# A change to a kernel

A Trainium2 kernel in raw Bass. Each change is traced through the code before it is run; then its result is given, and at the end why.

## The inputs

From the reference program:

~~~python
D_MODEL = 1024
BATCH = 1
SEQ = 256
DEPTH = 2
HEAD_DIM = 64
N_HEADS_TOTAL = D_MODEL // HEAD_DIM
N_SB_HEADS = N_HEADS_TOTAL // 4
DIL_GROUPS = ((128, 1), (512, 4), (2048, 16))
N_DIL_GROUPS = len(DIL_GROUPS)
HEADS_PER_GROUP = (N_HEADS_TOTAL - N_SB_HEADS) // N_DIL_GROUPS
N_DIL_HEADS = HEADS_PER_GROUP * N_DIL_GROUPS
D_DIL = N_DIL_HEADS * HEAD_DIM
D_DIL_OUT = HEADS_PER_GROUP * HEAD_DIM
D_SB = N_SB_HEADS * HEAD_DIM
D_IN = 3 * D_DIL + 3 * D_SB + 2 * D_MODEL
D_FF = 128 * ((8 * D_MODEL // 3 + 127) // 128)
ROPE_THETA = 500000.0
ROPE_DIM = HEAD_DIM // 4
Q_BLOCK = 128
RMS_EPS = 1e-6
ROPE_THETA_2 = 10000.0
NORM_EPS = 1e-6
NEG = -1e30
BRANCH_W = D_MODEL // 2
N_BRANCH = 4
NSA_HEADS = BRANCH_W // HEAD_DIM
NSA_KV = 2
NSA_R = NSA_HEADS // NSA_KV
CMP_LEN = 32
CMP_STRIDE = 16
CMP_HIDDEN = 256
SEL_LEN = 64
SEL_TOPK = 16
NSA_WINDOW = 512
SEL_Q_CHUNK = 32
FORCE_BONUS = 1e3
SWA_HEADS = BRANCH_W // HEAD_DIM
SWA_KV = 2
SWA_R = SWA_HEADS // SWA_KV
def setup_inputs(seed=0):
    out = dict(first_inputs(seed))
    for name, value in second_inputs(seed + 1).items():
        if name != "x":
            out[name + "_2"] = value
    return out
def setup_inputs(seed=0):
    import zlib
    import numpy as np
    out = dict(_drawn_inputs(seed))
    spreads = {}
    factors = {'swa_sinks_2': 5.754, 'conv_b_2': 4.17, 'conv_ln_b_2': 8.0, 'ffn_conv_b_2': 4.95}
    for name, (base, spread) in spreads.items():
        noise = np.random.default_rng([zlib.crc32(name.encode()), seed]).standard_normal(out[name].shape)
        drawn = base * np.exp(spread * noise) if base else spread * noise
        out[name] = jnp.asarray(drawn.astype(out[name].dtype))
    for name, factor in factors.items():
        out[name] = (out[name] * factor).astype(out[name].dtype)
    return out
~~~

## The kernel

This version passes the check below. Parts that the changes do not touch are left out, as marked.

~~~python
import numpy as np
import concourse.bass as bass
from concourse import mybir
from contextlib import ExitStack
F32 = mybir.dt.float32
F32R = mybir.dt.float32r
ALU = mybir.AluOpType
ACT = mybir.ActivationFunctionType
AX = mybir.AxisListType
P = 128
SEQ = 256
TT = SEQ // P
D = 1024
KC = D // P
DH = 64
FF = 2816
DEPTH = 2
EPS = 1e-6
BIG = 1e30
QSCALE = DH ** -0.5
ARENA = 12656
UNIT = 2048
UC = UNIT // KC
RING = 3
PAIRS = FF // UC
HALF = D // 2
# ... lines 27 to 39 left out
SWA_JOBS = NSA_H // 2
# ... lines 41 to 54 left out
BRC = 4
PAR_TILES = (16, 104, 96, 124, 124, 88, 88, 88, 88)
PAR_START = tuple(sum(PAR_TILES[:i]) for i in range(len(PAR_TILES)))
PAR_COLS = sum(PAR_TILES)
C_FFN1, C_MIX, C_FFN2, C_FINAL, C_MIXPRE, C_MIXPOST, C_FFNPRE, C_FFNPOST = 0, 16, 32, 48, 56, 72, 88, 104
C_CONVB, C_LNG, C_LNB, C_POOLS, C_POS = 120, 128, 136, 144, 152
C_CONVW = PAR_START[3]
# ... lines 62 to 68 stand in the diff
JOB_AT = 13
JOBS = SWA_JOBS + NSA_H
# ... lines 71 to 77 left out
BRANCH_ORDER = (2, 3, 1, 0)
FILLS = M2_W1 + NBR * 8
# ... lines 80 to 85 stand in the diff
BLK_STEPS = 8
SC_STEPS, SC_DEN = 4, 7
# ... lines 88 to 90 left out
def col_before(table, e):
    return sum(table[x] for x in COL_NORMS[:e])
# ... lines 93 to 150 left out
    return (np.eye(P, dtype=np.float32), np.ascontiguousarray(c1, np.float32), np.ascontiguousarray(c2, np.float32))
def hybrid_network(nc, A, ident_in, c1_in, c2_in, out):
    with ExitStack() as ctx:
        def sb(name, cols, dt=F32):
            return ctx.enter_context(nc.sbuf_tensor(name, [P, cols], dt))[:, :]
        def sem(name):
            return ctx.enter_context(nc.semaphore(name))
        def sems(name, n):
            return [sem(f"{name}{i}") for i in range(n)]
# ... lines 160 to 162 left out
        raw = view(sb("raw", RING * UNIT), s=RING, n=UNIT)
        whi = view(sb("whi", RING * UNIT, F32R), s=RING, n=UNIT)
        wlo = view(sb("wlo", RING * UNIT, F32R), s=RING, n=UNIT)
# ... lines 166 to 168 left out
        hhi = view(sb("hhi", KC * SEQ, F32R), c=KC, t=SEQ)
        phase(1)
        hlo = view(sb("hlo", KC * SEQ, F32R), c=KC, t=SEQ)
# ... lines 172 to 176 left out
        brhi = view(sb("brhi", 2 * BRC * SEQ, F32R), b=2, c=BRC, t=SEQ)
        phase(5)
        brlo = view(sb("brlo", 2 * BRC * SEQ, F32R), b=2, c=BRC, t=SEQ)
# ... lines 180 to 187 left out
        col_std, col_rec, col_tmp = (sb(n, 4) for n in ("col_std", "col_rec", "col_tmp"))
# ... lines 189 to 191 left out
        ones = sb("ones", P)
        consts = sb("consts", max(C1_N, C2_N))
        zeros = sb("zeros", 512, mybir.dt.bfloat16)
        eps_col = sb("eps_col", 1)
        gates = view(sb("gates", 16 * SEQ), c=16, t=SEQ)
        arena = sb("arena", ARENA)
        ps = ctx.enter_context(nc.psum_tensor("ps", [P, 8, 512], F32))[:, :, :]
        rstd_b = rstd[:, 0:SEQ]
# ... lines 200 to 205 left out
        xtok = view(arena[:, 0:TT * D], t=TT, n=D)
# ... lines 207 to 271 left out
        diag, diag1 = (view(x, t=TT, n=P) for x in (ssum, std[:, 0:SEQ]))
# ... lines 273 to 310 left out
        def bank(b, a=0, n=512):
            return ps[:, b, a:a + n]
        def banks(b, n):
            return ps.rearrange("p b n -> p (b n)")[:, b * 512:b * 512 + n]
        def par_col(c):
            return par[:, bass.ds(c, 1)]
        raw_ready = sems("raw_ready", RING)
# ... lines 318 to 325 stand in the diff
        x_turned, par_turned, par_ready, out_turned, out_copied_0, out_copied_1 = (
# ... lines 327 to 332 stand in the diff
        acc_done = sem("acc_done")
        gate_taken, act_done, scaled_done, up_taken, hid_hi, hid_ready = (
            sem(n) for n in ("gate_taken", "act_done", "scaled_done", "up_taken", "hid_hi", "hid_ready"))
        (unit_taken, rot_done, cos_done, sin_done, rope_done, s_half, s_done, s_taken, min_done, p_done, rec_done, p_normed,
         t_done, pt_taken, pv_done, ob_hi, ob_ready, gate_on, sb_z, sb_abs, sb_exp, sb_ln, sb_step, sb_after, sb_w,
         sb_wm, sb_pv, wp_done, gated, y_done, y_hi, y_ready) = (sem("m1_" + n) for n in (
# ... lines 339 to 341 left out
        (small_in, post_step, pad_zero, conv_first, conv_gate, conv_up,
# ... lines 343 to 346 left out
         pool_hi, pool_lo, gates_on, br_done, gated2, y2_done, y2_hi, y2_ready) = (sem("m2_" + n) for n in (
# ... lines 348 to 367 left out
        OUTPUTS = {1: (1, 0), 3: (1, 2), SWA_JOBS + 3: (1, 0), SWA_JOBS + 7: (1, 2)}
# ... lines 369 to 398 left out
            return f if f < 2 else 5 if f == 2 else (f - 3) % 2
        def bank2_free(f):
# ... lines 401 to 406 stand in the diff
                sp.wait_ge(lo_ready[slot], uses)
                sp.dma_start(raw[:, slot, 0:n].rearrange("p (k c) -> p k c", k=src.shape[1]), src) \
                    .then_inc(raw_ready[slot], 16)
            def block_of(w, l, r0, k, c0, n):
                return w.rearrange("l d c -> (l d) c")[bass.ds(l * w.shape[1] + r0, k * P), bass.ds(c0, n)] \
                    .rearrange("(k p) c -> p k c", p=P)
            def cols(w, l, c0, n=UC):
# ... lines 414 to 416 left out
            def ffn(l, uses, s0, w_gate, up0, w_up, w_down):
# ... lines 418 to 420 left out
                for p in range(1, PAIRS):
                    load(2, UNIT, uses(l, s0) + p - 1, cols(w_gate, l, p * UC))
                    if (l, s0, p) == (0, 0, 1) and uses is uses1:
                        for dst, src in par_loads:
                            sp.dma_start(dst, src).then_inc(par_in, 16)
                        sp.dma_start(consts[:, 0:C1_N], c1_in).then_inc(c1_in_s, 16)
                    load(0, UNIT, uses(l, s0) + p, cols(w_up, l, up0 + p * UC))
                    load(1, UNIT, uses(l, s0) + p, rows(w_down, l, (p - 1) * UC, UC // P))
                load(2, UNIT, uses(l, s0) + PAIRS - 1, rows(w_down, l, (PAIRS - 1) * UC, UC // P))
            def out_proj(l, uses, s, w):
                r = 0
                for k in OUT_CHUNKS:
# ... lines 433 to 442 stand in the diff
                for i in range(M1_PROJ):
                    load((s0 + i) % RING, UNIT, uses1(l, s0 + i), cols(A["w_in"], l, i * UC))
                for i, w in ((M1_PROJ, "w_proj_dil"), (M1_PROJ + 1, "w_proj_sb")):
                    load((s0 + i) % RING, UNIT, uses1(l, s0 + i), rows(A[w], l, 0, UNIT // D))
                out_proj(l, uses1, s0 + M1_OUT, A["w_out"])
                ffn(l, uses1, s0 + M1_END, A["ffn2_w_gate"], 0, A["ffn2_w_up"], A["ffn2_w_down"])
# ... lines 449 to 478 left out
            for n in range(2):
                half = slice(n * D // 2, (n + 1) * D // 2)
                sp.wait_ge(out_copied_1, n + 1)
                sp.dma_start(out[0, P:SEQ, half], otok[:, 1, half]).then_inc(out_s, 16)
            sp.wait_ge(out_s, 16 * 2 * TT)
        @block.tensor
        def _(pe):
# ... lines 486 to 491 left out
            def warm(n):
                for _ in range(n):
                    pe.matmul(bank(0), zeros[:, 0:P], zeros[:, :], start=True, stop=True, skip_group_check=True)
# ... lines 495 to 502 stand in the diff
                        c = k * UC + half * P
                        last = mm3(bank(b, half * SEQ, SEQ), whi[:, slot, c:c + P], wlo[:, slot, c:c + P], hhi[:, k, :],
                                   hlo[:, k, :], k == 0 and half == 0, k == KC - 1)
                    if k == KC - 1:
                        last.then_inc(used[slot], 1)
                for k in range(KC):
                    pe.wait_ge(h_ready, h_base + k + 1)
# ... lines 510 to 543 left out
            def project_tokens(slot, c0, n, width, o):
                for t in range(TT):
                    for k in range(KC):
                        c = k * width + c0
                        tok = slice(t * P, (t + 1) * P)
                        pe.matmul(o[:, t, :], hhi[:, k, tok], whi[:, slot, c:c + n], start=(k == 0), stop=False)
                        pe.matmul(o[:, t, :], hlo[:, k, tok], whi[:, slot, c:c + n], start=False, stop=False)
                        last = pe.matmul(o[:, t, :], hhi[:, k, tok], wlo[:, slot, c:c + n], start=False,
                                         stop=(k == KC - 1))
                return last
# ... lines 554 to 560 stand in the diff
                last.then_inc(stats_done, 1)
            def ffn(uses, f, start, odd, m=None):
                fp = f * PAIRS
# ... lines 564 to 581 left out
                        last.then_inc(used[slot], 1)
                start()
                for p in range(1, PAIRS):
                    if p >= 2:
                        pe.wait_ge(gate_taken, fp + p - 1)
                    if f == 0 and p == PAR_PAIR + 2:
                        pe.wait_ge(par_ready, len(PAR_TILES))
                    column_block(2, uses(0) + p - 1, gate_bank(p, odd))
# ... lines 590 to 595 stand in the diff
                pe.wait_ge(hid_ready, fp + PAIRS)
                down(2, uses(0) + PAIRS - 1, 0, False, True)
# ... lines 598 to 605 left out
            def out_proj(uses, s, y_ready, y_before, m=None):
                kc = 0
                for n in OUT_CHUNKS:
# ... lines 609 to 623 left out
                    if not final or m is None:
                        last.then_inc(used[slot], 1)
# ... lines 626 to 635 stand in the diff
                widened(post_event(m), (diag,))
                warm(WARM_POST)
            def pre_start(m, units, hn):
# ... lines 639 to 653 left out
            for t, done in ((0, x_in_0), (1, x_in_1)):
                pe.wait_ge(done, 16)
                for c in range(KC):
                    last = pe.transpose(bank(4 + c // 2, (c % 2) * SEQ + t * P, P), xtok[:, t, c * P:(c + 1) * P], ident)
                    if t == 1:
                        last.then_inc(x_turned, 1)
                if t == 0:
                    n = PAR_TILES[0]
                    pe.wait_ge(gain_in, 16)
# ... lines 663 to 811 left out
            def mixer2(l):
                hn = 3 * DEPTH + 2 * l
# ... lines 814 to 859 left out
                def times_v(j):
                    done = sum(x < j for x in OUTPUTS)
# ... lines 862 to 870 left out
                    first, final = j < SWA_JOBS, j < SWA_JOBS or kind == 1
# ... lines 872 to 1030 left out
            for c in range(KC):
                pe.wait_ge(x_updated, KC * X_EVENTS + c + 1 - KC)
# ... lines 1033 to 1037 left out
        def _(act):
            for t, done in ((0, x_in_0), (1, x_in_1)):
                act.dma_start(xtok[:, t, :], A["x"][0, t * P:(t + 1) * P, :]).then_inc(done, 16)
            act.dma_start(parrow[0:PAR_TILES[0], 0, :], chunks("norm_ffn1")).then_inc(gain_in, 16)
            def split_hi(slot, uses, n=UNIT):
                act.wait_ge(raw_ready[slot], 16 * uses + 16)
                act.wait_ge(used[slot], uses)
# ... lines 1045 to 1051 stand in the diff
            def enter_norm(n, gain):
                for c in range(KC):
                    act.wait_ge(x_updated, KC * n + c + 1)
                    h_high(par_col(gain + c), c)
                    norm_squares(n, c)
            def column_roots(e, src, n=0):
                act.wait_ge(col_sum, col_before(COL_SUMS, e + 1))
                act.activation(col_std[:, n:n + TT], src, ACT.Sqrt, bias=eps_col).then_inc(col_root, 1)
            def keep_wide(e):
                act.wait_ge(col_wide, e + 1)
                act.activation(rstd_b, bank(3, 0, SEQ), ACT.Copy).then_inc(col_kept, 1)
            def column_norm(e, x_event, gain, split):
                for c in range(KC):
                    act.wait_ge(x_updated, KC * x_event + c + 1)
# ... lines 1066 to 1068 left out
                    act.activation(sq[:, c % 4, :], xT[:, c, :], ACT.Square).then_inc(col_sq, 1)
# ... lines 1070 to 1075 left out
            def final_norm(split):
                act.wait_ge(fold_ready, 1)
                column_norm(0, 3 * DEPTH, fold, split)
                column_roots(0, bank(2, 0, 2 * TT).rearrange("p (t n) -> p t n", n=2)[:, :, 0])
                act.wait_ge(col_step, 3)
# ... lines 1081 to 1087 stand in the diff
                if n == 0:
                    first_norm()
# ... lines 1090 to 1096 stand in the diff
                    act.activation(act_out, gate_sb, ACT.Silu).then_inc(act_done, 1)
                def hidden_hi(p, buf):
                    act.wait_ge(up_taken, fp + p + 1)
                    act.activation(hidhi[:, buf, :, :], hidf, ACT.Copy).then_inc(hid_hi, 1)
                activate(0)
                split_hi(0, uses(0) + 1)
                hidden_hi(0, 0)
                for it in range(0, (PAIRS - 1) // 2):
                    for j in range(2):
                        p = it * 2 + (j + 1)
                        split_hi(1, uses(0) + p)
                        activate(p)
                        split_hi(2, uses(0) + p)
                        split_hi(0, uses(0) + p + 1)
                        hidden_hi(p, (j + 1) % 2)
                        if f == 0 and p == PAR_PAIR:
                            turned_par()
# ... lines 1114 to 1144 stand in the diff
                    s = s0 + i + 2
                    n = D if i + 2 in (M1_OUT, M1_OUT + 1) else UNIT
                    split_hi(s % RING, uses1(l, s), n)
                def probabilities(n):
                    pair, t = job1_of(n)
                    act.wait_ge(min_done, l * M1_JOBS + n + 1)
                    for i in range(2):
                        x = s1_of(pair, t)[:, i, :]
                        act.activation(x, x, ACT.Exp, bias=mn1[:, pair, t, i:i + 1], scale=-1.0,
                                       accum_out=den1[:, pair, t, i:i + 1]).then_inc(p_done, 1)
                def normalize(n):
                    pair, t = job1_of(n)
                    act.wait_ge(rec_done, l * M1_JOBS + n + 1)
                    for i in range(2):
                        x = s1_of(pair, t)[:, i, :]
                        act.activation(x, x, ACT.Copy, scale=rec1[:, pair, t, i:i + 1]).then_inc(p_normed, 1)
                def turned(n):
                    act.wait_ge(t_done, l * M1_TURNS + n + 1)
                    if n:
                        act.wait_ge(pv_done, l * M1_TURNS + n)
# ... lines 1165 to 1185 stand in the diff
                    for g in SB_GATES.get(i, ()):
                        gate_unit(l, g)
                    if i == SB_AT + 1:
# ... lines 1189 to 1191 left out
                        act.activation(sb_a, sb_a, ACT.Exp, scale=-1.0).then_inc(sb_exp, 1)
                        act.wait_ge(sb_exp, l + 1)
                        act.activation(sb_a, sb_a, ACT.Ln, bias=1.0).then_inc(sb_ln, 1)
                next_split(M1_PROJ)
                gate_unit(l, M1_PROJ - 1)
                for c in range(KC):
# ... lines 1198 to 1200 left out
                    act.activation(hhi[:, c, :], mixed1[:, c, :], ACT.Copy, scale=0.5).then_inc(y_hi, 1)
                for i in range(M1_PROJ + 2, M1_END):
                    next_split(i)
            def gate_unit(l, i):
                act.wait_ge(unit_taken, l * M1_PROJ + i + 1)
                part = gates[:, 2 * (i - M1_GATE):2 * (i - M1_GATE) + 2, :]
                act.activation(part, part, ACT.Tanh, scale=0.5).then_inc(gate_on, 1)
# ... lines 1208 to 1222 left out
            def ffn_conv(uses, l):
# ... lines 1224 to 1226 left out
                def last_tap(p, w):
                    act.wait_ge((gate_taken, up_taken)[w], fp + p + 1)
                    act.wait_ge(scaled_done, fp + p)
                    for c in range(2):
                        ch = C_FCONV + l * (4 * FCH) + w * (FCH // 2) + p * 2 + c
                        act.activation(conv2[:, w, c, :], pad2[:, w, c, 2:], ACT.Identity, scale=par_col(ch + 2 * FCH),
                                       bias=par_col(ch + 3 * FCH)).then_inc(conv_first, 1)
# ... lines 1234 to 1266 left out
            def mixer2(l):
                def next_split(i):
                    n = {M2_AG: KC * 24, M2_OUT: D, M2_OUT + 1: D}.get(i + 2, UNIT)
                    split_hi((i + 2) % RING, uses2(l, i + 2), n)
                def probabilities(j):
                    n = l * JOBS + j
                    b = j % 2
                    act.wait_ge(mn2_step, mn_steps(l, j + 1))
                    for i in range(2):
                        for t, part in ((0, slice(0, P)), (1, slice(P, 3 * P))):
                            x = s2[:, b, i, part]
                            act.activation(x, x, ACT.Exp, bias=mn2[:, b, t, i:i + 1], scale=-1.0,
                                           accum_out=den2[:, b, t, i:i + 1]).then_inc(p2_done, 1)
                    if j < SWA_JOBS:
                        act.activation(es[:, b, :, :], dsk[:, b, :, :], ACT.Exp).then_inc(p2_done, 1)
                def normalize(j):
                    act.wait_ge(rec2_done, rec_steps(l, j + 1))
                    for i in range(2):
                        for t, part in ((0, slice(0, P)), (1, slice(P, 3 * P))):
                            x = s2[:, j % 2, i, part]
                            act.activation(x, x, ACT.Copy, scale=rec2[:, j % 2, t, i:i + 1]).then_inc(p2_normed, 1)
# ... lines 1288 to 1309 left out
                for i in range(M2_OUT):
# ... lines 1311 to 1344 left out
                    if i == POOL_AT + 1:
                        act.wait_ge(pool_mm, l + 1)
                        for g in range(4):
                            act.activation(brhi[:, 0, g, :], bank(5 + g // 2, (g % 2) * SEQ, SEQ), ACT.Copy,
                                           scale=par_col(C_POOLS + BRC * l + g)).then_inc(pool_hi, 1)
# ... lines 1350 to 1370 left out
                    if i == LN_AT + 5:
                        act.wait_ge(ln_step, l * 3 + 2)
                        for c in range(BRC):
                            act.activation(silu_out[:, c, :], conv_acc[:, c, :], ACT.Silu, scale=par_col(C_LNG + BRC * l + c),
                                           bias=par_col(C_LNB + BRC * l + c)).then_inc(silu_done, 1)
# ... lines 1376 to 1393 left out
            for n in range(2):
                half = slice(n * D // 2, (n + 1) * D // 2)
                act.wait_ge(out_turned, n + 1)
                act.activation(otok[:, 0, half], bank(n), ACT.Copy).then_inc(out_copied_0, 1)
# ... lines 1398 to 1401 left out
        def _(pool):
            pool.memset(zeros, 0.0).then_inc(setup_done, 1)
            pool.memset(ones, 1.0 / D).then_inc(setup_done, 1)
            pool.memset(eps_col, EPS).then_inc(setup_done, 1)
            pool.memset(neg_ones, -1.0).then_inc(setup_done, 1)
            pool.memset(zero_col, 0.0).then_inc(setup_done, 1)
            def sum_squares(n):
                for c in range(1, KC):
                    pool.wait_ge(sq_ready, KC * n + c + 1)
                    if c > 1:
                        pool.wait_ge(ssum_step, n * (KC - 1) + c - 1)
                    pool.tensor_tensor(ssum, sq[:, 0, :] if c == 1 else ssum, sq[:, c % 4, :], ALU.add) \
# ... lines 1414 to 1427 stand in the diff
                ffn(2 * l + 1, 3 * l + 2)
            def zero(dst, done):
                column = zero_col.unsqueeze(2).broadcast_to(dst.shape)
                pool.tensor_tensor(dst, column, column, ALU.add).then_inc(done, 1)
            def ffn_conv(l):
                fp = (2 * DEPTH + l) * PAIRS
                pool.wait_ge(h_ready, KC * (3 * DEPTH + 2 + 2 * l))
# ... lines 1435 to 1441 left out
            def mixer2(l):
                pool.wait_ge(h_ready, KC * (3 * DEPTH + 1 + 2 * l))
# ... lines 1444 to 1450 left out
        def _(dve):
            def split_lo(slot, uses, n=UNIT):
                dve.wait_ge(hi_ready[slot], uses + 1)
                dve.tensor_tensor(wlo[:, slot, 0:n], raw[:, slot, 0:n], whi[:, slot, 0:n].bitcast(F32), ALU.subtract) \
                    .then_inc(lo_ready[slot], 1)
            def h_lo(hn, gain, c):
                dve.wait_ge(h_hi, KC * hn + c + 1)
# ... lines 1458 to 1466 stand in the diff
                else:
                    dve.wait_ge(used[done_slot], done_uses + 1)
                dve.scalar_tensor_tensor(xT[:, c, :], bank(4 + c // 2, (c % 2) * SEQ, SEQ), scale, xT[:, c, :],
                                         ALU.mult, ALU.add).then_inc(x_updated, 1)
            def ffn(uses, f, n):
# ... lines 1472 to 1485 left out
                def hidden_lo(p, buf):
                    dve.wait_ge(hid_hi, fp + p + 1)
                    dve.tensor_tensor(hidlo[:, buf, :, :], hidf.rearrange("p (c t) -> p c t", c=2),
                                      hidhi[:, buf, :, :].bitcast(F32), ALU.subtract).then_inc(hid_ready, 1)
# ... lines 1490 to 1503 left out
            def update_and_norm(a, slot, u, scale, hn, gain):
                for c in range(KC + 1):
                    if c < KC:
                        update(a, slot, u, scale, c)
                    if c >= 1:
                        h_lo(hn, gain, c - 1)
            def gains(at):
                return par[:, at:at + KC]
            def first_norm():
                def take(b):
# ... lines 1514 to 1538 stand in the diff
                return e + (4 if e else 0)
            def widen(rec, dst):
                return dve.scalar_tensor_tensor(dst, ident_two, float(D), rec.unsqueeze(2).broadcast_to([P, TT, P]), ALU.mult, ALU.mult)
            def column_rstd(e, rec):
                dve.wait_ge(col_root, roots_before(e) + 1)
                dve.reciprocal(rec, col_std[:, 0:TT]).then_inc(col_step, 1)
                dve.wait_ge(col_step, steps_before(e) + 1)
                widen(rec, diag).then_inc(col_diag, 1)
            def final_rstd():
                first, second, both = col_rec[:, 0:TT], col_rec[:, TT:2 * TT], rstd[:, SEQ:SEQ + TT]
                dve.wait_ge(col_root, 1)
                dve.reciprocal(first, col_std[:, 0:TT]).then_inc(col_step, 1)
                dve.wait_ge(col_step, 1)
                dve.tensor_tensor(col_tmp[:, 0:TT], bank(2, 0, 2 * TT).rearrange("p (t n) -> p t n", n=2)[:, :, 1], first, ALU.mult).then_inc(col_step, 1)
                dve.wait_ge(col_step, 2)
                dve.tensor_tensor(col_tmp[:, 0:TT], col_tmp[:, 0:TT], first, ALU.mult).then_inc(col_step, 1)
                widen(first, diag1)
                dve.wait_ge(col_root, 2)
                dve.reciprocal(second, col_std[:, TT:2 * TT]).then_inc(col_step, 1)
                dve.wait_ge(col_step, 4)
                dve.tensor_tensor(both, first, second, ALU.mult).then_inc(col_step, 1)
                dve.wait_ge(col_step, 5)
                widen(both, diag).then_inc(col_diag, 1)
                dve.wait_ge(col_kept, 1)
            def final_update(c):
                dve.scalar_tensor_tensor(xT[:, c, :], xT[:, c, :], par_col(C_FINAL + c), bank(3, SEQ, SEQ), ALU.mult, ALU.mult) \
                    .then_inc(x_updated, 1)
# ... lines 1566 to 1570 left out
            def mixer1(l):
                s0 = FFN_UNITS
                def next_split(i):
                    s = s0 + i + 2
                    n = D if i + 2 in (M1_OUT, M1_OUT + 1) else UNIT
                    split_lo(s % RING, uses1(l, s), n)
                def done(i):
                    dve.wait_ge(used[(s0 + i) % RING], uses1(l, s0 + i) + 1)
                def take(i):
                    done(i)
                    out2 = bank(bank1_of(i)).rearrange("p (c t) -> p c t", c=2)
                    if i < M1_V or M1_SBQ <= i <= M1_SBK:
                        c = 2 * i if i < M1_V else 2 * (i - 3)
                        scale = QSCALE if i < M1_K or i == M1_SBQ else 1.0
                        dve.scalar_tensor_tensor(qk[:, c:c + 2, :], out2, scale, rstd_over(2), ALU.mult, ALU.mult) \
                            .then_inc(unit_taken, 1)
                    elif i < M1_GATE:
                        c = (i - M1_V) * UC if i < M1_SBQ else (M1_SBQ - M1_V) * UC
                        dve.tensor_tensor(vtok[:, :, c:c + UC], out2,
                                          rstd[:, SEQ:SEQ + TT].unsqueeze(2).broadcast_to([P, TT, UC]), ALU.mult) \
                            .then_inc(unit_taken, 1)
                    else:
                        c = 2 * (i - M1_GATE)
                        dve.tensor_tensor(gates[:, c:c + 2, :], out2, rstd_over(2), ALU.mult).then_inc(unit_taken, 1)
# ... lines 1595 to 1605 left out
                def softmax(n):
                    pair, t = job1_of(n)
                    x = s1_of(pair, t)
                    if t:
                        src = banks(2, 2 * NG * SEQ).rearrange("p (i n) -> p i n", i=2)
                        mask = mask1.unsqueeze(1).broadcast_to([P, 2, NG * SEQ])
                    else:
                        src = ps[:, 2:4, 0:NG * P]
                        mask = mask0.unsqueeze(1).broadcast_to([P, 2, NG * P])
                    dve.wait_ge(s_done, l * M1_JOBS + n + 1)
                    dve.scalar_tensor_tensor(x, src, -1.0, mask, ALU.mult, ALU.add).then_inc(s_taken, 1)
                    dve.wait_ge(s_taken, l * M1_JOBS + n + 1)
                    dve.tensor_reduce(mn1[:, pair, t, :], x, AX.X, ALU.min).then_inc(min_done, 1)
                def denominators(n):
                    pair, t = job1_of(n)
                    dve.wait_ge(p_done, (l * M1_JOBS + n + 1) * 2)
                    dve.reciprocal(rec1[:, pair, t, :], den1[:, pair, t, :]).then_inc(rec_done, 1)
                def masked(dst, src):
                    for a, m, w in ((0, past0, SEQ), (SBH * SEQ, past1, P)):
                        d, s = (x[:, a:a + SBH * w].rearrange("p (h t) -> p h t", h=SBH) for x in (dst, src))
# ... lines 1626 to 1636 stand in the diff
                        dve.wait_ge(sb_step, l * SB_STEPS + 1)
                        masked(sb_a, sb_b)
                        dve.wait_ge(sb_step, l * SB_STEPS + 3)
                        dve.tensor_tensor(sb_b, banks(2, SBN), sb_b, ALU.subtract).then_inc(sb_step, 1)
# ... lines 1641 to 1654 stand in the diff
                                          brhi[:, 0, 2:4, :].bitcast(F32), ALU.subtract).then_inc(ob_ready, 1)
# ... lines 1656 to 1663 stand in the diff
                def y_lo(c):
                    dve.wait_ge(y_hi, l * KC + c + 1)
                    dve.scalar_tensor_tensor(hlo[:, c, :], mixed1[:, c, :], 0.5, hhi[:, c, :].bitcast(F32), ALU.mult,
                                             ALU.subtract).then_inc(y_ready, 1)
# ... lines 1668 to 1718 left out
            def ffn_conv(uses, l):
# ... lines 1720 to 1724 left out
                def take(p, w, slot, u):
                    dve.wait_ge(used[slot], u + 1)
                    dve.wait_ge(conv_first, (cp + p) * 4)
                    dve.wait_ge((conv_gate, conv_up)[w], (cp + p) * 4)
                    b = 1 if w else gate_bank(p, 2)
                    dve.tensor_tensor(pad2[:, w, :, 2:], bank(b).rearrange("p (c t) -> p c t", c=2), rstd_over(2), ALU.mult) \
                        .then_inc((gate_taken, up_taken)[w], 1)
                def taps(p, w):
                    done = (conv_gate, conv_up)[w]
# ... lines 1734 to 1776 left out
            def mixer2(l):
                two = lambda x: x.rearrange("p (c t) -> p c t", c=2)
                rstd_t = rstd[:, SEQ:SEQ + TT]
                def next_split(i):
                    n = {M2_AG: KC * 24, M2_OUT: D, M2_OUT + 1: D}.get(i + 2, UNIT)
                    split_lo((i + 2) % RING, uses2(l, i + 2), n)
                def done(i):
                    dve.wait_ge(used[i % RING], uses2(l, i) + 1)
                def take(i):
# ... lines 1786 to 1798 left out
                    scale = None
                    if i < M2_CONV:
                        dst, scale = qa[:, 2 * i:2 * i + 2, :], QSCALE
# ... lines 1802 to 1811 left out
                    elif M2_DQ <= i < M2_POOL:
                        c = 2 * (i - M2_DQ)
                        dst, scale = dqr[:, c:c + 2, :], QSCALE
# ... lines 1815 to 1860 left out
                def softmax(j):
                    n = l * JOBS + j
                    b = j % 2
                    dve.wait_ge(s2_done, n + 1)
                    if j >= 2:
                        dve.wait_ge(t2_done, n - 1)
                    dve.scalar_tensor_tensor(s2[:, b, :, :], ps[:, 2:4, 0:3 * P], -1.0, window if j < SWA_JOBS else causal,
                                             ALU.mult, ALU.add).then_inc(s2_taken, 1)
                    dve.wait_ge(s2_taken, n + 1)
                    m = mn_steps(l, j)
                    dve.tensor_reduce(mn2[:, b, 0, :], s2[:, b, :, 0:P], AX.X, ALU.min).then_inc(mn2_step, 1)
                    dve.tensor_reduce(mn2[:, b, 1, :], s2[:, b, :, P:], AX.X, ALU.min).then_inc(mn2_step, 1)
                    if j < SWA_JOBS:
                        dve.wait_ge(sinks_negated, l + 1)
                        sinks = neg_sinks[:, 2 * j:2 * j + 2].unsqueeze(1).broadcast_to([P, TT, 2])
                        dve.wait_ge(mn2_step, m + 2)
                        dve.tensor_tensor(mn2[:, b, :, :], mn2[:, b, :, :], sinks, ALU.min).then_inc(mn2_step, 1)
                        dve.wait_ge(mn2_step, m + 3)
                        dve.tensor_tensor(dsk[:, b, :, :], mn2[:, b, :, :], sinks, ALU.subtract).then_inc(mn2_step, 1)
                def denominators(j):
                    n = l * JOBS + j
                    b = j % 2
                    r = rec_steps(l, j)
                    if j < SWA_JOBS:
                        dve.wait_ge(p2_done, p_steps(l, j + 1))
                        dve.tensor_tensor(den2[:, b, :, :], den2[:, b, :, :], es[:, b, :, :], ALU.add).then_inc(rec2_done, 1)
                        dve.wait_ge(rec2_done, r + 1)
                        dve.reciprocal(rec2[:, b, :, :], den2[:, b, :, :]).then_inc(rec2_done, 1)
                    else:
                        c, kind = job_of(j)
                        dve.wait_ge(p2_done, p_steps(l, j + 1))
                        dve.reciprocal(rec2[:, b, :, :], den2[:, b, :, :]).then_inc(rec2_done, 1)
                        dve.wait_ge(rec2_done, r + 1)
                        gate = ga.rearrange("p t (b h) -> p t b h", b=3)[:, :, 1 + kind, 2 * c:2 * c + 2]
                        dve.tensor_tensor(rec2[:, b, :, :], rec2[:, b, :, :], gate, ALU.mult).then_inc(rec2_done, 1)
# ... lines 1896 to 2108 left out
~~~

## The check

Each version is built for the chip and then run in the instruction-level simulator with its race detector on. The run must end, and the outputs must be finite and agree with the reference within bounds. A version can fail by a data race, a semaphore race, a deadlock, NaN or inf, wrong values, a read of memory that it has not written, or a refusal by the build. The simulator fills memory that was never written with NaN and refuses most reads of bytes that still belong to an earlier tile. The race detector takes semaphore waits and drains, with what follows from them, as order. Queue order serves between TensorE's matmuls and transposes, except in the row-tile case below; on another engine it does not order a compute instruction's write after an earlier compute instruction's read, whatever the distance. It also counts as data races, when nothing orders them, two engines on one PSUM bank and 32-partition quadrant, reads included; two matmuls from different row tiles of one tiling mode into one bank and quadrant; and two Pool instructions in which different Q7 cores both read or both write the same 16 partitions, the cores being counted from each operand's start partition. A wait on an engine's compute instruction covers its earlier compute instructions. Most reads of SBUF or PSUM bytes last written under another tensor's name are refused, padding included.

## Change 1, to the kernel above

~~~diff
--- before.py
+++ after.py
@@ -62,7 +62,7 @@
 C_FCONV = PAR_START[5]
 FCH = 2 * FF // P
 SCORES_AT = {7: 0, 8: 1, 9: 2, 10: 3}
-TURNS_AT = {10: 0, 11: 1, 12: 2, 13: 3, 14: 4, 15: 5}
+TURNS_AT = {11: 0, 12: 1, 13: 2, 14: 3, 15: 4, 16: 5}
 M1_JOBS, M1_TURNS = len(SCORES_AT), len(TURNS_AT)
 SB_AT = 13
 SB_GATES = {14: (12, 13), 17: (14, 15, 16), 18: (17,), 19: (18,)}
@@ -80,6 +80,7 @@
 SB_STEPS = 5
 N_SETUP = 5
 ENTER_LAG = 3
+FIRST_LAG = 4
 WARM_START, WARM_ROOT, WARM_POST = 9, 4, 8
 PAR_PAIR = 5
 N_SMALL = 5
@@ -318,8 +319,9 @@
         hi_ready = sems("hi_ready", RING)
         lo_ready = sems("lo_ready", RING)
         used = sems("used", RING)
-        x_in_0, x_in_1, gain_in, first_in, first_hi, first_lo = (
-            sem(n) for n in ("x_in_0", "x_in_1", "gain_in", "first_in", "first_hi", "first_lo"))
+        x_in_0, x_in_1, gain_in, first_hi, first_lo = (
+            sem(n) for n in ("x_in_0", "x_in_1", "gain_in", "first_hi", "first_lo"))
+        first_in = sems("first_in", 3)
         par_in, ident_in_s, c1_in_s, c2_in_s, out_s = (sem(n) for n in ("par_in", "ident_in", "c1_in", "c2_in", "out_s"))
         fold_ready, col_sq, col_sum, col_root, col_step, col_diag, col_wide, col_kept = (
             sem(n) for n in ("fold_ready", "col_sq", "col_sum", "col_root", "col_step", "col_diag", "col_wide", "col_kept"))
@@ -327,6 +329,8 @@
             sem(n) for n in ("x_turned", "par_turned", "par_ready", "out_turned", "out_copied_0", "out_copied_1"))
         setup_done = sem("setup_done")
         x_updated = sem("x_updated")
+        first_sq, first_root, first_rec, first_diag, first_wide, first_kept = (
+            sem(n) for n in ("first_sq", "first_root", "first_rec", "first_diag", "first_wide", "first_kept"))
         h_hi, h_ready = sem("h_hi"), sem("h_ready")
         sq_ready, ssum_step, stats_done, std_done, rstd_ready = (
             sem(n) for n in ("sq_ready", "ssum_step", "stats_done", "std_done", "rstd_ready"))
@@ -401,6 +405,7 @@
             return 0 if f < 3 else f - 2 if f < 5 else f - 1
         def gate_bank(p, odd):
             return odd if p % 2 else 0
+        FIRST_PARTS = ((0, 1, first_in[0]), (1, 2, first_in[1]), (2, KC // 2, first_in[2]))
         @block.sync
         def _(sp):
             def load(slot, n, uses, src):
@@ -433,10 +438,9 @@
                     load(s % RING, k * D, uses(l, s), rows(w, l, r, k))
                     s, r = s + 1, r + k * P
             sp.dma_start(ident, ident_in).then_inc(ident_in_s, 16)
-            for n, done in ((0, first_in), (1, raw_ready[0])):
-                k = KC // 2
-                sp.dma_start(raw[:, 0, n * UNIT // 2:(n + 1) * UNIT // 2].rearrange("p (k c) -> p k c", k=k),
-                             block_of(A["ffn1_w_gate"], 0, n * HALF, k, 0, UC)).then_inc(done, 16)
+            for a, b, done in (*FIRST_PARTS, (KC // 2, KC, raw_ready[0])):
+                sp.dma_start(raw[:, 0, a * UC:b * UC].rearrange("p (k c) -> p k c", k=b - a),
+                             block_of(A["ffn1_w_gate"], 0, a * P, b - a, 0, UC)).then_inc(done, 16)
             for l in range(0, DEPTH):
                 ffn(l, uses1, 0, A["ffn1_w_gate"], 0, A["ffn1_w_up"], A["ffn1_w_down"])
                 s0 = FFN_UNITS
@@ -495,8 +499,8 @@
             def enter(units, h_base, lag, after_k, after, first=False):
                 def chunk(b, k):
                     slot, uses = units[b]
-                    if first and b == 0 and k == 0:
-                        pe.wait_ge(first_lo, 1)
+                    if first and b == 0 and k < KC // 2:
+                        pe.wait_ge(first_lo, sum(a <= k for a, _, _ in FIRST_PARTS))
                     elif k == (KC // 2 if first and b == 0 else 0):
                         unit_ready(slot, uses)
                     for half in range(2):
@@ -554,7 +558,7 @@
             def acc(c):
                 return bank(4 + c // 2, (c % 2) * SEQ, SEQ)
             def norm_stats(n):
-                pe.wait_ge(ssum_step, (n + 1) * (KC - 1))
+                pe.wait_ge(ssum_step, n * (KC - 1))
                 pe.matmul(bank(2, 0, SEQ), ones, ssum, start=True, stop=True)
                 for t in range(TT):
                     last = pe.matmul(bank(2, SEQ + t, 1), ssum[:, t * P:(t + 1) * P], ones[:, 0:1], start=True, stop=True)
@@ -590,6 +594,10 @@
                     pe.wait_ge(up_taken, fp + p)
                     column_block(0, uses(0) + p, 1)
                     pe.wait_ge(hid_ready, fp + p)
+                    if f == 0 and p == 1:
+                        pe.wait_ge(x_updated, KC)
+                    if f == 0 and p == 2:
+                        pe.wait_ge(first_kept, 1)
                     if f == 0 and p == PAR_PAIR:
                         turn_par()
                     down(1, uses(0) + p, (p - 1) % 2, p == 1, False)
@@ -626,10 +634,12 @@
                     s, kc = s + 1, kc + n
             def plain_start(units, hn, first=False):
                 if first:
-                    enter(units, KC * hn, KC, lambda k: None, lambda: None, True)
-                    norm_stats(hn)
+                    enter(units, KC * hn, FIRST_LAG, lambda k: None, first_rstd, True)
                 else:
                     enter(units, KC * hn, ENTER_LAG, lambda k: None, lambda: norm_stats(hn))
+            def first_rstd():
+                pe.wait_ge(first_diag, 1)
+                pe.matmul(bank(3, 0, SEQ), ones, diag.rearrange("p t n -> p (t n)"), start=True, stop=True).then_inc(first_wide, 1)
             def post_end(m):
                 post_sums(m, KC // 2 - 1)
                 warm(WARM_ROOT)
@@ -1045,7 +1055,7 @@
                 act.activation(whi[:, slot, 0:n], raw[:, slot, 0:n], ACT.Copy).then_inc(hi_ready[slot], 1)
             def norm_squares(n, c):
                 if c >= 4:
-                    act.wait_ge(ssum_step, n * (KC - 1) + max(1, c - 4))
+                    act.wait_ge(ssum_step, (n - 1) * (KC - 1) + max(1, c - 4))
                 act.activation(sq[:, c % 4, :], xT[:, c, :], ACT.Square).then_inc(sq_ready, 1)
             def h_high(gain, c):
                 act.activation(hhi[:, c, :], xT[:, c, :], ACT.Copy, scale=gain).then_inc(h_hi, 1)
@@ -1081,7 +1091,7 @@
                 act.activation(col_std[:, TT:2 * TT], col_tmp[:, 0:TT], ACT.Sqrt, bias=eps_col).then_inc(col_root, 1)
                 keep_wide(0)
             def norm_std(n):
-                act.wait_ge(stats_done, n + 1)
+                act.wait_ge(stats_done, n)
                 act.activation(std, bank(2, 0, SEQ + TT), ACT.Sqrt, bias=eps_col).then_inc(std_done, 1)
             def ffn(uses, f, n, gain):
                 fp = f * PAIRS
@@ -1090,7 +1100,11 @@
                 else:
                     enter_norm(n, gain)
                 split_hi(2, uses(0))
-                norm_std(n)
+                if n == 0:
+                    act.wait_ge(first_wide, 1)
+                    act.activation(rstd_b, bank(3, 0, SEQ), ACT.Copy).then_inc(first_kept, 1)
+                else:
+                    norm_std(n)
                 def activate(p):
                     act.wait_ge(gate_taken, fp + p + 1)
                     act.wait_ge(scaled_done, fp + p)
@@ -1114,31 +1128,45 @@
                 split_hi(1, uses(0) + PAIRS)
             def first_norm():
                 def high(c):
-                    act.wait_ge(x_updated, c + 1)
-                    h_high(par_col(C_FFN1 + c), c)
+                    act.wait_ge(x_turned, 2 * (c // 2) + 2)
+                    act.activation(hhi[:, c, :], bank(4 + c // 2, (c % 2) * SEQ, SEQ), ACT.Copy, scale=par_col(C_FFN1 + c)) \
+                        .then_inc(h_hi, 1)
+                def first_part(n):
+                    a, b, loaded = FIRST_PARTS[n]
+                    act.wait_ge(loaded, 16)
+                    act.activation(whi[:, 0, a * UC:b * UC], raw[:, 0, a * UC:b * UC], ACT.Copy).then_inc(first_hi, 1)
+                def squares(t):
+                    act.wait_ge((x_in_0, x_in_1)[t], 16)
+                    act.activation(gates[:, 4 * t:4 * t + 4, :].rearrange("p c t -> p (c t)"), xtok[:, t, :], ACT.Square,
+                                   accum_out=col_tmp[:, t:t + 1]).then_inc(first_sq, 1)
+                squares(0)
                 act.wait_ge(par_turned, 1)
                 act.activation(par[:, 0:PAR_TILES[0]], bank(2, 0, PAR_TILES[0]), ACT.Copy).then_inc(par_ready, 1)
                 act.wait_ge(par_ready, 1)
+                first_part(0)
                 high(0)
+                first_part(1)
                 high(1)
-                act.wait_ge(first_in, 16)
-                act.activation(whi[:, 0, 0:UNIT // 2], raw[:, 0, 0:UNIT // 2], ACT.Copy).then_inc(first_hi, 1)
-                for c in range(2, 6):
-                    high(c)
+                first_part(2)
+                high(2)
+                high(3)
                 act.wait_ge(raw_ready[0], 16)
                 act.activation(whi[:, 0, UNIT // 2:], raw[:, 0, UNIT // 2:], ACT.Copy).then_inc(hi_ready[0], 1)
+                high(4)
+                split_hi(1, 0)
+                high(5)
                 high(6)
                 high(7)
-                split_hi(1, 0)
-                for c in range(KC):
-                    norm_squares(0, c)
+                squares(1)
+                act.wait_ge(first_sq, 2)
+                act.activation(col_std[:, 0:TT], col_tmp[:, 0:TT], ACT.Sqrt, scale=1.0 / D, bias=eps_col).then_inc(first_root, 1)
             def turned_par():
                 for i, n in enumerate(PAR_TILES[1:]):
                     act.wait_ge(par_turned, 2 + i // 4)
                     at = PAR_START[i + 1]
                     act.activation(par[:, at:at + n], bank(2 + i // 4, (i % 4) * P, n), ACT.Copy).then_inc(par_ready, 1)
             act.wait_ge(setup_done, N_SETUP)
-            act.activation(col_tmp[:, 2:3], eps_col, ACT.Copy)
+            act.activation(col_tmp[:, 2:3], eps_col, ACT.Sqrt)
             def mixer1(l):
                 s0 = FFN_UNITS
                 def next_split(i):
@@ -1165,21 +1193,21 @@
                     act.activation(pt1, ps[:, 5:7, 0:3 * P], ACT.Copy).then_inc(pt_taken, 1)
                 enter_norm(3 * l + 1, C_MIX + KC * l)
                 for i in range(M1_PROJ):
-                    if i - 2 in SCORES_AT:
-                        normalize(SCORES_AT[i - 2])
+                    next_split(i)
+                    if i == 0:
+                        norm_std(3 * l + 1)
                     if i - 1 in TURNS_AT:
                         turned(TURNS_AT[i - 1])
-                    if i == SB_AT + 4:
+                    if i - 3 in SCORES_AT:
+                        normalize(SCORES_AT[i - 3])
+                    if i == SB_AT + 5:
                         act.wait_ge(pv_done, (l + 1) * M1_TURNS)
                         act.activation(brhi[:, 0, 0:2, :], bank(7), ACT.Copy).then_inc(ob_hi, 1)
                     if i == SB_AT + 6:
                         act.wait_ge(sb_pv, l + 1)
                         act.activation(brhi[:, 0, 2:4, :], bank(5), ACT.Copy).then_inc(ob_hi, 1)
-                    next_split(i)
-                    if i == 0:
-                        norm_std(3 * l + 1)
-                    if i - 1 in SCORES_AT:
-                        probabilities(SCORES_AT[i - 1])
+                    if i - 2 in SCORES_AT:
+                        probabilities(SCORES_AT[i - 2])
                     if i == SB_AT + 4:
                         act.wait_ge(sb_step, l * SB_STEPS + 5)
                         act.activation(sb_b, sb_b, ACT.Exp).then_inc(sb_w, 1)
@@ -1414,14 +1442,17 @@
                         .then_inc(ssum_step, 1)
             def ffn(f, n):
                 fp = f * PAIRS
-                sum_squares(n)
+                if n:
+                    sum_squares(n - 1)
+                else:
+                    pool.wait_ge(first_kept, 1)
                 for p in range(0, PAIRS):
                     pool.wait_ge(act_done, fp + p + 1)
                     pool.wait_ge(up_taken, fp + p)
                     pool.tensor_tensor(scaled.rearrange("p (c t) -> p c t", c=2), act_out.rearrange("p (c t) -> p c t", c=2),
                                        rstd_over(2), ALU.mult).then_inc(scaled_done, 1)
             def mixer1(l):
-                sum_squares(3 * l + 1)
+                sum_squares(3 * l)
             for l in range(0, DEPTH):
                 ffn(2 * l, 3 * l)
                 mixer1(l)
@@ -1458,9 +1489,12 @@
                 dve.scalar_tensor_tensor(hlo[:, c, :], xT[:, c, :], gain[:, c:c + 1], hhi[:, c, :].bitcast(F32),
                                          ALU.mult, ALU.subtract).then_inc(h_ready, 1)
             def norm_rstd(n):
-                dve.wait_ge(std_done, n + 1)
+                if n == 0:
+                    dve.wait_ge(first_kept, 1)
+                    return
+                dve.wait_ge(std_done, n)
                 dve.reciprocal(rstd, std).then_inc(rstd_ready, 1)
-                dve.wait_ge(rstd_ready, n + 1)
+                dve.wait_ge(rstd_ready, n)
             def update(a, done_slot, done_uses, scale, c):
                 if c < KC - 2:
                     dve.wait_ge(acc_done, a * (KC // 2 - 1) + c // 2 + 1)
@@ -1514,25 +1548,36 @@
                     dve.wait_ge(x_turned, 2 * b + 2)
                     dve.tensor_copy(xT[:, 2 * b:2 * b + 2, :], bank(4 + b).rearrange("p (c t) -> p c t", c=2)).then_inc(x_updated, 2)
                 def low(c):
-                    h_lo(0, gains(C_FFN1), c)
-                take(0)
-                take(1)
+                    dve.wait_ge(h_hi, c + 1)
+                    dve.scalar_tensor_tensor(hlo[:, c, :], bank(4 + c // 2, (c % 2) * SEQ, SEQ), par_col(C_FFN1 + c),
+                                             hhi[:, c, :].bitcast(F32), ALU.mult, ALU.subtract).then_inc(h_ready, 1)
+                def first_part(n):
+                    a, b, _ = FIRST_PARTS[n]
+                    x = slice(a * UC, b * UC)
+                    dve.wait_ge(first_hi, n + 1)
+                    dve.tensor_tensor(wlo[:, 0, x], raw[:, 0, x], whi[:, 0, x].bitcast(F32), ALU.subtract).then_inc(first_lo, 1)
                 dve.wait_ge(par_ready, 1)
+                first_part(0)
                 low(0)
+                first_part(1)
                 low(1)
-                dve.wait_ge(first_hi, 1)
-                h = UNIT // 2
-                dve.tensor_tensor(wlo[:, 0, 0:h], raw[:, 0, 0:h], whi[:, 0, 0:h].bitcast(F32), ALU.subtract).then_inc(first_lo, 1)
-                take(2)
+                first_part(2)
                 low(2)
                 low(3)
-                take(3)
-                low(4)
+                h = UNIT // 2
                 dve.wait_ge(hi_ready[0], 1)
                 dve.tensor_tensor(wlo[:, 0, h:], raw[:, 0, h:], whi[:, 0, h:].bitcast(F32), ALU.subtract).then_inc(lo_ready[0], 1)
-                for c in range(5, KC):
-                    low(c)
+                low(4)
                 split_lo(1, 0)
+                low(5)
+                low(6)
+                low(7)
+                dve.wait_ge(first_root, 1)
+                dve.reciprocal(col_rec[:, 0:TT], col_std[:, 0:TT]).then_inc(first_rec, 1)
+                dve.wait_ge(first_rec, 1)
+                widen(col_rec[:, 0:TT], diag).then_inc(first_diag, 1)
+                for b in range(KC // 2):
+                    take(b)
             def roots_before(e):
                 return e + (1 if e else 0)
             def steps_before(e):
@@ -1626,11 +1671,13 @@
                         dve.tensor_tensor(d, s, m, ALU.mult).then_inc(sb_step, 1)
                 dve.wait_ge(c1_in_s, 16)
                 for i in range(M1_PROJ):
+                    if i - 3 in SCORES_AT:
+                        denominators(SCORES_AT[i - 3])
+                    if i - 1 in SCORES_AT:
+                        softmax(SCORES_AT[i - 1])
                     next_split(i)
                     if i == 0:
                         norm_rstd(3 * l + 1)
-                    if i - 1 in SCORES_AT:
-                        softmax(SCORES_AT[i - 1])
                     if i == SB_AT + 2:
                         dve.wait_ge(sb_ln, l + 1)
                         dve.scalar_tensor_tensor(sb_b, banks(2, SBN), 0.0, sb_a, ALU.max, ALU.add).then_inc(sb_step, 1)
@@ -1641,14 +1688,14 @@
                     if i == SB_AT + 4:
                         dve.wait_ge(sb_after, l + 1)
                         dve.tensor_tensor(sb_b, banks(2, SBN), sb_b, ALU.add).then_inc(sb_step, 1)
-                        dve.wait_ge(ob_hi, 2 * l + 1)
-                        dve.tensor_tensor(brlo[:, 0, 0:2, :], bank(7).rearrange("p (c t) -> p c t", c=2),
-                                          brhi[:, 0, 0:2, :].bitcast(F32), ALU.subtract).then_inc(ob_ready, 1)
                     if i == SB_AT + 5:
                         dve.wait_ge(sb_w, l + 1)
                         for a, m, w in ((0, past0, SEQ), (SBH * SEQ, past1, P)):
                             x = sb_b[:, a:a + SBH * w].rearrange("p (h t) -> p h t", h=SBH)
                             dve.tensor_tensor(x, x, m, ALU.mult).then_inc(sb_wm, 1)
+                        dve.wait_ge(ob_hi, 2 * l + 1)
+                        dve.tensor_tensor(brlo[:, 0, 0:2, :], bank(7).rearrange("p (c t) -> p c t", c=2),
+                                          brhi[:, 0, 0:2, :].bitcast(F32), ALU.subtract).then_inc(ob_ready, 1)
                     if i == SB_AT + 6:
                         dve.wait_ge(ob_hi, 2 * l + 2)
                         dve.tensor_tensor(brlo[:, 0, 2:4, :], bank(5).rearrange("p (c t) -> p c t", c=2),
@@ -1656,8 +1703,6 @@
                     take(i)
                     if 1 <= i <= M1_V:
                         rope(i - 1)
-                    if i - 1 in SCORES_AT:
-                        denominators(SCORES_AT[i - 1])
                 next_split(M1_PROJ)
                 dve.wait_ge(gate_on, (l + 1) * (M1_PROJ - M1_GATE))
                 tmp = m1["ropes"].rearrange("p (c t) -> p c t", c=2)
~~~

### Trace

1. Hunks in order.
- `TURNS_AT` moves from 10..15 to 11..16; six entries remain.
- `FIRST_LAG = 4` is added.
- `first_in` becomes three semaphores; six `first_*` semaphores and `FIRST_PARTS` are new.
- SP loads slot 0 of `raw` in four DMAs: chunks 0, 1, 2-3 and 4-7.
- PE `enter` waits on `first_lo` at 1, 2 and 3. `norm_stats` counts drop one round. ffn 0 gains waits on `x_updated` and `first_kept`. `first_rstd` writes bank 3.
- ACT `norm_squares` and `norm_std` counts drop one round. `first_norm` now reads banks 4-7 directly, writes squares into `gates`, and sums into `col_tmp`. The dummy activation becomes Sqrt.
- ACT mixer1 moves `normalize`, `probabilities`, `turned` and the bank 7 copy.
- Pool drops the round 0 sum and waits on `first_kept`.
- DVE `norm_rstd` counts shift. `low` reads banks 4-7, and the four `take` copies come last. Mixer1 moves `softmax`, `denominators` and the bank 7 low part.

2. Slot 0 loading. UC = 2048/8 = 256. The parts are columns 0:256, 256:512, 512:1024 and 1024:2048, with row starts 0, 128, 256 and 512. They are disjoint and cover the slot. Each of the first three has its own semaphore, reaching 16 once, and the last uses `raw_ready[0]`, as before. Each count is therefore unambiguous.

3. Do the first weights reach PE in order? ACT increments `first_hi` once per part; DVE waits n+1 and increments `first_lo`. For PE, `sum(a <= k ...)` with a = 0, 1, 2 gives 1, 2, 3, 3 for k = 0..3. At k = 4 `unit_ready` applies. Every chunk is covered.

4. New statistics. `squares(t)` waits for its `x_in`, reads 1024 columns of `xtok` and writes 4*256 = 1024 columns of `gates`. The accumulator output goes to `col_tmp[:, t:t+1]`. ACT waits `first_sq` 2 before Sqrt reads both columns, with scale 1/D. DVE waits `first_root`, takes the reciprocal, waits `first_rec`, and widens with factor D. PE waits `first_diag`; `ones` holds 1/D, so the contraction in bank 3 gives each token's reciprocal root on all partitions. ACT waits `first_wide` and copies 256 columns to `rstd_b`. The values are right and each link has a wait.

5. Is `ssum`, the storage behind `diag`, overwritten too early? Pool waits `first_kept` 1 before its loop, and `sum_squares(0)` for the mixer comes later. `first_kept` follows `first_wide`, which follows the matmul reading `diag`. That is closed.

6. Shifted counts. The first later norm is n = 1. `enter_norm(1)` raises `sq_ready` from 0 to 8; Pool's `sum_squares(0)` waits 2..8 and raises `ssum_step` to 7. `norm_stats(1)` waits 7, `norm_std(1)` waits `stats_done` 1, and `norm_rstd(1)` waits `std_done` 1. For n = 4, PE waits 28, the end of four rounds. `norm_squares(1, 4)` waits 0 + max(1, 0) = 1. These agree.

7. Banks 4-7 at start. PE transposes chunk c into bank `4 + c // 2`, columns `(c % 2) * SEQ` on. `x_turned` rises only at t = 1, so `act.wait_ge(x_turned, 2 * (c // 2) + 2)` gives 2 for c = 0 and 1, covering both chunks of bank 4. For c = 6 and 7 it gives 8. PE writes are ordered before ACT's reads.

8. May ACT and DVE meet in one of these banks? ACT now runs `high(2)`, `high(3)` back to back: `bank(4 + c // 2, ...)` is bank 5 for both, columns 0:256 and 256:512, on all 128 partitions. DVE's `low(2)` waits `dve.wait_ge(h_hi, c + 1)`, which is `h_hi >= 3`, met when `high(2)` completes. It then reads `bank(4 + c // 2, ...)`, bank 5 columns 0:256. So `low(2)` comes after `high(2)`, but its relation to `high(3)` needs an edge.

9. Search for that edge. `low(2)` to `high(3)`: `high(3)` waits only on `x_turned` 4, a PE semaphore whose transposes do not wait for `low(2)`, which itself needs the finished bank. `low(2)` increments `h_ready`, and no ACT line between `high(2)` and `high(3)` waits on it. `high(3)` to `low(2)`: that would need `h_hi >= 4`, while `low(2)` asks for 3. DVE's earlier waits are `first_hi` 3 and `h_hi` 2, both raised before `high(3)`. No edge exists in either direction.

10. Does anything separate them for the chip? Both use the same bank and all four quadrants. The disjoint columns do not help: the Trainium skill's page "PSUM — Partial Sum Buffer" says two engines on one bank and quadrant collide even when both read and the columns are disjoint. The check also counts reads. This is a finding. The older code avoided it here, because only DVE read these banks in `take`, and `h_high` and `h_lo` read `xT` in SBUF.

11. Other trips. `low(0)` waits `h_hi` 1, while `high(1)` reads bank 4 with only `first_part(1)` between, which waits on a DMA and not on DVE. `low(4)` against `high(5)` on bank 6 and `low(6)` against `high(7)` on bank 7 have the same shape: `split_hi(1, 0)` waits on slot 1's data and on `used[1] >= 0`, not on DVE. Each pair is unordered.

12. Later reuse of banks 4-7. The `take` copies run after `first_root`, which follows every `high`, so they do not meet ACT's reads. PE waits `x_updated` 8 before the first `down` at p = 1. Banks 4-7 are free by then.

13. Bank 3. PE waits `first_kept` 1 at p = 2, after ACT's copy. ffn 0's `norm_rstd` waits the same semaphore. That is closed.

14. Mixer1 moves. The bank 7 high copy is at i = 18 on ACT; DVE's low part, also at 18, waits `ob_hi` 2l+1, which follows it. `probabilities(0)` moves to i = 9 and `denominators(0)` to i = 10; `normalize(0)` is also at 10 and `turned(0)` at 12. Per job the order is kept. PE's mixer1 schedule is left out, so a slot cycle there cannot be decided.

15. Weighing. The startup fault is certain on every schedule as a missing order, and precedes all of mixer1. The data, weight and statistics paths themselves are consistent, so wrong values are not the expected first report. The forecast is a PSUM bank race between ACT `high(c + 1)` and DVE `low(c)` for even c, first on bank 4 with c = 0, and most plainly on bank 5 with c = 2.

Verdict before the run: it fails with a data race (chance of passing: 6 in 100).

### Result

The version failed with a data race.

~~~text
PsumBankConflict: PSUM bank conflict (core 0): DVE READ(ps) and the earlier Activation READ(ps) both use PSUM bank 4, partitions 0-31, and nothing orders them: the earlier instruction is Activation instruction #10 and engine DVE is only synchronized with Activation instructions through #8.
Prior Instruction I-19267 : ACT Activation wait:S[x_turned]>=2 out=[dt.float32r@hhi_set+256:[[2048, 128], [1, 256]]] in=[dt.float32@ps_set+2304:[[4096, 128], [1, 256]], 0, dt.float32@par_set+1:[[816, 128], [1, 1]], 0] func=ActivationFunctionType.Copy  update:S[h_hi]++1
Current Instruction I-22167 : DVE TensorScalarPtr wait:S[h_hi]>=1 out=[dt.float32r@hlo_set:[[2048, 128], [1, 256]]] in=[dt.float32@ps_set+2048:[[4096, 128], [1, 256]], dt.float32@par_set:[[816, 128], [1, 1]], dt.float32@hhi_set:[[2048, 128], [1, 256]]] op0=AluOpType.mult reverse0=False op1=AluOpType.subtract reverse1=False apply_transpose=False is_tensor_scalar_addr=False is_scalar_tensor_tensor=True is_tensor_tensor_scan=False negate_second_output=False  update:S[h_ready]++1
~~~

## Trying a fix

Steps 8 to 11 found this fault; step 11 names the reported pair. Activation #10 reads `ps` at 2304, bank 4 columns 256 on, which is `high(1)`; the DVE read at 2048 is `low(0)`, whose `h_hi` >= 1 reaches only #8. A repair must make both `high` reads of a bank precede either `low`.

~~~diff
--- before.py
+++ after.py
@@ -1549,5 +1549,5 @@
                     dve.tensor_copy(xT[:, 2 * b:2 * b + 2, :], bank(4 + b).rearrange("p (c t) -> p c t", c=2)).then_inc(x_updated, 2)
                 def low(c):
-                    dve.wait_ge(h_hi, c + 1)
+                    dve.wait_ge(h_hi, 2 * (c // 2) + 2)
                     dve.scalar_tensor_tensor(hlo[:, c, :], bank(4 + c // 2, (c % 2) * SEQ, SEQ), par_col(C_FFN1 + c),
                                              hhi[:, c, :].bitcast(F32), ALU.mult, ALU.subtract).then_inc(h_ready, 1)
~~~

For c = 0..7 the wait becomes 2, 2, 4, 4, 6, 6, 8, 8, so ACT has left a bank before DVE reads it, for all four banks. No ACT line in `first_norm` waits on DVE's low parts or on PE's projections, so the higher counts close no cycle. The `take` copies already follow `first_root`. The remaining risk is a second fault behind this one, chiefly in the rearranged mixer1 schedule, whose TensorE half is left out. Chance of passing: 84 in 100.

The patched version failed with a data race.

~~~text
PsumBankConflict: PSUM bank conflict (core 0): PE WRITE(ps) and the earlier Activation READ(ps) both use PSUM bank 3, partitions 0-31, and nothing orders them: the earlier instruction is Activation instruction #23 and engine PE is only synchronized with Activation instructions through #22. Two engines may not access one 2048-byte PSUM bank within the same 32-partition quadrant at the same time, reads included and whether or not their bytes overlap (here partitions 0-127 on Activation and 0-127 on PE): the bank is one single-ported RAM per partition and the hardware does not arbitrate. On trn2 the NEFF runs to completion and NRT reports TRAINIUM_NC_ERROR_TYPE_PSUM_COLLISION (NRT_EXEC_COMPLETED_WITH_ERR, code 1004), a colliding read can return corrupted data and a colliding Activation or DVE write is mostly dropped; measured for every pairing of a PE write, an Activation read or write and a DVE read or write in one block, clean across quadrants and across banks. Order the two with a semaphore wait, or put them on different banks. (neuron-cc's scheduler fences such pairs, in a pass conc
~~~

### A second try, on top of the first

The first fault is gone; a second, which it hid, now shows. Activation #23 counts out to the copy of `bank(3, 0, SEQ)` that raises `first_kept`, and #22 to `split_hi(2, uses(0))`. PE knows of #22 once it waits for slot 2, which `column_block(2, ..., gate_bank(p, odd))` does at p = 1. That block likely writes bank 3 (the value of `odd` is left out). The change put the spread of `diag` in bank 3, yet PE waits for `first_kept` only at p = 2, after both projections of p = 1. Step 13 accepted that wait without asking what p = 1 writes. The repair needs `first_kept` before the gate block of p = 1, the first reuse, so the wait moves there; every later write to the bank stays covered.

~~~diff
--- before.py
+++ after.py
@@ -589,4 +589,6 @@
                     if p >= 2:
                         pe.wait_ge(gate_taken, fp + p - 1)
+                    if f == 0 and p == 1:
+                        pe.wait_ge(first_kept, 1)
                     if f == 0 and p == PAR_PAIR + 2:
                         pe.wait_ge(par_ready, len(PAR_TILES))
@@ -597,6 +599,4 @@
                     if f == 0 and p == 1:
                         pe.wait_ge(x_updated, KC)
-                    if f == 0 and p == 2:
-                        pe.wait_ge(first_kept, 1)
                     if f == 0 and p == PAR_PAIR:
                         turn_par()
~~~

PE now writes nothing to bank 3 between the matmul that raises `first_wide` and the end of ACT's copy. The wait cannot lock: `start()` has issued that matmul, and before the copy ACT needs only slot 2's load and `first_wide`. `turn_par` at p = 5 stays covered. The count of 1 is raised once. What remains is the rearranged mixer1 schedule, whose PE half is left out and could still hide a fault. Chance of passing: 84 in 100.

The patched version passed the check.

Both waits together pass the check. They are real order and cure both faults. The first hunk alone failed, the second was not run alone, and the patched version was not run on a chip. The first try said that a repair must put both `high` reads of a bank before either `low`; that is one way, and the rule asks only for order in one direction or the other, so `high(c + 1)` could also wait for `low(c)`. Given up are the overlaps of `low(c)` with `high(c + 1)` for even c, and of the p = 1 gate block with ACT's copy out of bank 3. That this block writes bank 3 was inferred from the message and its counts, since `odd` is left out; the pass agrees with it.

## Why change 1 failed

The deciding rule is in the check's text and the Trainium skill's page "PSUM — Partial Sum Buffer": two engines may not be on one bank and 32-partition quadrant together, reads of disjoint columns included. Before the change ACT's `high` and DVE's `low` took their input from `xT` in SBUF, and only DVE's `take` read banks 4 to 7 there.

The second fault falls under the same rule, here a TensorE write against an ACT read. It was absent before because the first norm's statistics went to bank 2, with no copy out of bank 3 at that point.

On a chip an overlap raises `PSUM_COLLISION`, and colliding reads mostly return wrong data, so the failing version could be harmed whenever such accesses overlap (not run).

The trace in hindsight. The forecast was right, and by the real cause. Steps 8 to 10 decided it, and step 11 named the exact pair on bank 4.

Step 13 closed wrongly. It took the `first_kept` wait at p = 2 as enough, but the p = 1 `column_block(2, ..., gate_bank(p, odd))` stands before that wait. The second run reported the race on bank 3, and it was gone once the wait stood ahead of that block.

Step 14 left a mixer1 slot cycle undecided, because PE's lines there are left out. The patched version keeps every mixer1 line of the change and passed, so there is no such cycle.

To carry over. When a change makes two engines read PSUM directly instead of an SBUF copy, check the waits per bank and 32-partition quadrant, not per chunk: every read there by one engine must be ordered, in either direction, against every read there by the other. When a wait guards a bank, check it against the first later access by another engine to the same bank and quadrant, read or write, not only the later loop trips.
